# A change to a kernel

A Trainium2 kernel in Tile for eight cores. Each change is traced through the code before it is run; then its result is given, and at the end why.

## The inputs

From the reference program:

~~~python
D_MODEL = 1024
BATCH = 1
SEQ = 1024
DEPTH = 1
GRID_W = 64
CTX_LEN = 256
MLSTM_HEADS = 4
MLSTM_DH = 128
MLSTM_W = MLSTM_HEADS * MLSTM_DH
MLSTM_CHUNK = 64
QK_CONV = 3
N_GATES = 4 * MLSTM_HEADS
ATTN_HEADS = 8
KV_HEADS = 2
ATTN_DH = 64
ATTN_W = ATTN_HEADS * ATTN_DH
KV_W = KV_HEADS * ATTN_DH
GQA_GROUP = ATTN_HEADS // KV_HEADS
WINDOW = 128
ATTN_BLOCK = 128
ROPE_BASE = 10000.0
ROPE_AXIS_PAIRS = ATTN_DH // 4
MIX_W = MLSTM_W + ATTN_W
IN_SPLITS = (2 * MLSTM_W, 3 * MLSTM_W, 4 * MLSTM_W, 4 * MLSTM_W + N_GATES,
             4 * MLSTM_W + N_GATES + ATTN_W, 4 * MLSTM_W + N_GATES + ATTN_W + KV_W)
IN_COLS = 4 * MLSTM_W + N_GATES + ATTN_W + 2 * KV_W
D_FF = 2816
FFN_CONV = 3
EPS = 1e-6
kernel_name = 'hymba_mlstm_swa_convglu_dit'
_drawn_inputs = setup_float32
def setup_float32(seed: int = 0) -> dict:
    key = jax.random.key(0)
    ks = jax.random.split(key, 20)
    nrm = lambda k, shape, s: jax.random.normal(k, shape, jnp.float32) * s
    f_bias = jnp.linspace(3.0, 6.0, MLSTM_HEADS, dtype=jnp.float32)
    zero_h = jnp.zeros((MLSTM_HEADS,), jnp.float32)
    gate_base = jnp.stack([zero_h, f_bias, zero_h, f_bias]).reshape(-1)
    return {
        'x': nrm(ks[0], (BATCH, SEQ, D_MODEL), 1.0),
        'c': nrm(ks[1], (BATCH, D_MODEL), 1.0),
        'ctx': nrm(ks[2], (BATCH, CTX_LEN, D_MODEL), 1.0),
        'c_ctx': nrm(ks[3], (D_MODEL,), 1.0),
        'w_ada': nrm(ks[4], (DEPTH, D_MODEL, 6 * D_MODEL), 0.5 * D_MODEL ** -0.5),
        'b_ada': nrm(ks[5], (DEPTH, 6 * D_MODEL), 0.02),
        'norm_mix': 1.0 + nrm(ks[6], (DEPTH, D_MODEL), 0.02),
        'norm_ffn': 1.0 + nrm(ks[7], (DEPTH, D_MODEL), 0.02),
        'w_in': nrm(ks[8], (DEPTH, D_MODEL, IN_COLS), D_MODEL ** -0.5),
        'gate_b': gate_base[None, :] + nrm(ks[9], (DEPTH, N_GATES), 0.1),
        'qk_conv_w': nrm(ks[10], (DEPTH, QK_CONV, 2 * MLSTM_W), QK_CONV ** -0.5),
        'qk_conv_b': nrm(ks[11], (DEPTH, 2 * MLSTM_W), 0.02),
        'mlstm_norm': 1.0 + nrm(ks[12], (DEPTH, MLSTM_W), 0.02),
        'attn_sink': nrm(ks[13], (DEPTH, ATTN_HEADS), 0.5),
        'w_out': nrm(ks[14], (DEPTH, MIX_W, D_MODEL), MIX_W ** -0.5),
        'w_up': nrm(ks[15], (DEPTH, D_MODEL, 2 * D_FF), D_MODEL ** -0.5),
        'ffn_conv_w': nrm(ks[16], (DEPTH, FFN_CONV, D_FF), FFN_CONV ** -0.5),
        'ffn_conv_b': nrm(ks[17], (DEPTH, D_FF), 0.02),
        'w_down': nrm(ks[18], (DEPTH, D_FF, D_MODEL), D_FF ** -0.5),
        'final_norm': 1.0 + nrm(ks[19], (D_MODEL,), 0.02),
    }
def setup_float32(seed=0):
    import zlib
    import numpy as np
    out = dict(_drawn_inputs(seed))
    spreads = {}
    factors = {'ctx': 3.172,
     'norm_mix': 8.0,
     'norm_ffn': 8.0,
     'qk_conv_b': 173.944,
     'mlstm_norm': 32.398,
     'attn_sink': 8.0,
     'ffn_conv_b': 23.414,
     'final_norm': 22.655}
    for name, (base, spread) in spreads.items():
        noise = np.random.default_rng([zlib.crc32(name.encode()), seed]).standard_normal(out[name].shape)
        drawn = base * np.exp(spread * noise) if base else spread * noise
        out[name] = jnp.asarray(drawn.astype(out[name].dtype))
    for name, factor in factors.items():
        out[name] = (out[name] * factor).astype(out[name].dtype)
    return out
def setup_inputs():
    return {k: jnp.asarray(v).astype(jnp.bfloat16) for k, v in setup_float32(0).items()}
~~~

## The kernel

This version passes the check below. Parts that the changes do not touch are left out, as marked.

~~~python
import math
import numpy as np
from concourse import bass, mybir
from concourse.libnrt import PhysicalAddress, get_dma_mask_from_physical, logical_to_physical_core_id
FP = mybir.dt.float32
BF = mybir.dt.bfloat16
HF = mybir.dt.float16
AF = mybir.ActivationFunctionType
ALU = mybir.AluOpType
AX = mybir.AxisListType
GROUPS = [list(range(8))]
D = 1024
# ... lines 13 to 15 left out
NEG = -30000.0
LNC = math.log(0.25 * 128 ** -0.5)
# ... lines 18 to 20 left out
def _consts():
# ... lines 22 to 31 left out
    causal = np.where(a[:, None] <= a[None, :], 0.0, NEG)
    mprev = np.where(a[None, :] >= a[:, None], 0.0, NEG)
    mnext = np.where(a[None, :] <= a[:, None], 0.0, NEG)
    i2 = np.zeros((128, 128))
    for n in range(10):
        i2[n, n] = -1.0
        i2[32 + n, n] = -1.0
    cb = np.concatenate([i, jj, r, causal, mprev, mnext, i2, np.ones((128, 128))], 1).astype(bf)
# ... lines 40 to 49 left out
    rope = np.stack([cs, csf]).astype(np.float16)
    sp_ = np.zeros((2, 128, 128))
    for m in list(range(8)) + [14, 15]:
# ... lines 53 to 58 left out
    return cb, cf, rope, perm
def kernel(tc, ins, outs):
    nc = tc.nc
    v, s, g, pe, sp = nc.vector, nc.scalar, nc.gpsimd, nc.tensor, nc.sync
# ... lines 63 to 67 left out
    x, ctx, w_in = ins["x"], ins["ctx"], ins["w_in"]
    pid = sp.partition_id()
    dr = pid // 4
    hd = pid % 4
    gpid = g.partition_id()
    gdr = gpid // 4
    ghd = gpid % 4
# ... lines 75 to 86 stand in the diff
            return PS.tile([128, 512], BF, name="mmb", tag="mm")
        def big():
            return PS2.tile([128, 1024], FP, name="big")
        WU = 45056
        WID = [768, 640, 768, 640]
        BOF = [0]
        for b in range(8):
            BOF.append(BOF[-1] + 16 * WID[b // 2])
        wada = [ar.tile([128, 4, 768], BF, name=f"wada{i}", offset=i * 6144) for i in range(2)]
        xraw = [ar.tile([128, D], BF, name=f"xraw{i}", offset=12288 + 2048 * i) for i in range(2)]
        xhat = [ar.tile([128, D], HF, name=f"xhat{i}", offset=20480 + 2048 * i) for i in range(2)]
        hTc = ar.tile([128, 8, 256], HF, name="hTc", offset=24576)
        w_q = ar.tile([128, 8, 128], BF, name="w_q", offset=28672)
        w_k = ar.tile([128, 8, 128], BF, name="w_k", offset=30720)
        w_a = ar.tile([128, 8, 128], BF, name="w_a", offset=32768)
        w_t = ar.tile([128, 8, 194], BF, name="w_t", offset=34816)
        uq = ar.tile([128, 1026], HF, name="uq", offset=37920)
        uk = ar.tile([128, 1026], HF, name="uk", offset=40000)
        ukc = ar.tile([128, 258], HF, name="ukc", offset=42080)
        q_aug = ar.tile([64, 1024], HF, name="q_aug", offset=WU + BOF[5])
        k_aug = ar.tile([64, 1280], HF, name="k_aug", offset=WU + BOF[5] + 2048)
        ua = ar.tile([128, 1280], HF, name="ua", offset=WU + BOF[5] + 4608)
        qc = ar.tile([128, 1024], HF, name="qc", offset=WU + BOF[5] + 7168)
        hX = [ar.tile([128, 8, 4, 128], HF, name=f"hX{i}", offset=WU + BOF[6] + 8192 * i) for i in range(2)]
        cc2 = P.tile([128, 2, 8], BF, name="cc2")
        wav = ins["w_ada"][0].rearrange("(p j) c -> p j c", p=128)
        x_own = P.tile([128, D], BF, name="x_own")
        cb = P.tile([128, 1024], BF, name="cb")
        cf = P.tile([128, 384], FP, name="cf")
        permt = P.tile([128, 512], HF, name="permt")
        sv = P.tile([128, 128], BF, name="sv")
        sv2 = P.tile([128, 128], BF, name="sv2")
        rowv = P.tile([128, 4], BF, name="rowv")
        warm = P.tile([128, 1], FP, name="warm")
# ... lines 121 to 128 left out
        sp.dma_start(out=wada[0][:], in_=wav[:, 0:4, :])
        sp.dma_start(out=wada[1][:], in_=wav[:, 4:8, :])
        s.dma_start(out=cc2[:, 0], in_=ins["c"][0].rearrange("(p j) -> p j", p=128))
        s.dma_start(out=cc2[:, 1], in_=ins["c_ctx"][:].rearrange("(p j) -> p j", p=128))
        rows(s, sv, 0, ins["norm_mix"][0], 8)
        rows(s, sv, 108, ins["b_ada"][0], 6)
        sp.dma_start(out=x_own[:], in_=x[0, bass.ds(pid * 128, 128), :])
        sp.dma_start(out=cb[:], in_=cb_d[:, :])
        sp.dma_start(out=permt[:], in_=perm_d[bass.ds(dr, 1), :, :].rearrange("o p f -> (o p) f"))
        for n in range(2):
            sp.dma_start(out=xraw[n][:], in_=ctx[0, bass.ds((dr * (1 - 2 * n) + n) * 128, 128), :])
        sp.dma_start(out=w_t[:, :, 0:128], in_=wi[:, :, bass.ds(hd * 128 + 1024, 128)])
        sp.dma_start(out=w_t[:, :, 128:192], in_=wi[:, :, bass.ds(dr * 64 + 2704, 64)])
        sp.dma_start(out=w_t[:, :, 192:193], in_=wi[:, :, bass.ds(dr * 8 + hd + 2048, 1)])
        sp.dma_start(out=w_t[:, :, 193:194], in_=wi[:, :, bass.ds(dr * 8 + hd + 2052, 1)])
        sp.dma_start(out=w_k[:], in_=wi[:, :, bass.ds(hd * 128 + 512, 128)])
        sp.dma_start(out=cf[:], in_=cf_d[:, :])
        qkw = ins["qk_conv_w"][0].rearrange("t (a q) -> (t a) q", a=2)
        g.dma_start(out=sv2[8:14, :], in_=qkw[:, bass.ds(ghd * 128, 128)])
        g.dma_start(out=sv2[14:16, :], in_=ins["qk_conv_b"][0].rearrange("(a q) -> a q", a=2)[:, bass.ds(ghd * 128, 128)])
        gbv = ins["gate_b"][0].rearrange("(g h) -> g h", h=4)
        g.dma_start(out=rowv[0:1, 0:1], in_=ins["gate_b"][0:1, bass.ds(gdr * 8 + ghd, 1)])
        g.dma_start(out=rowv[0:1, 1:2], in_=ins["gate_b"][0:1, bass.ds(gdr * 8 + ghd + 4, 1)])
        g.dma_start(out=rowv[0:1, 2:3], in_=ins["attn_sink"][0:1, bass.ds(gpid, 1)])
        svf = P.tile([128, 128], BF, name="svf")
        v.memset(svf[:], 0.0)
        rows(g, svf, 8, ins["norm_ffn"][0], 8)
        rows(g, svf, 16, ins["ffn_conv_w"][0].rearrange("a b -> (a b)"), 66)
        rows(g, svf, 82, ins["ffn_conv_b"][0], 22)
        rows(g, svf, 104, ins["mlstm_norm"][0], 4)
        rows(g, sv2, 0, ins["final_norm"][:], 8)
        ident, jperm, rot, causal, mprev, mnext, i2, ones_b = (cb[:, 128 * i:128 * i + 128] for i in range(8))
        ident_f, tri_f, ones_f = (cf[:, 128 * i:128 * i + 128] for i in range(3))
        perm, svperm, identh, jh = (permt[:, 128 * i:128 * i + 128] for i in range(4))
        th = P.tile([128, 2, 8], FP, name="th")
        sc2 = P.tile([128, 2, 8], HF, name="sc2")
        s.activation(out=th[:], in_=cc2[:], func=AF.Tanh, scale=0.5)
        v.tensor_scalar(th[:], th[:], 0.5, 0.5, ALU.mult, ALU.add)
        v.tensor_tensor(sc2[:], th[:], cc2[:], ALU.mult)
        adap = mm()
        for i in range(6):
# ... lines 170 to 176 stand in the diff
        nmix, badaT = svT[:, 0:8], svT[:, 108:114]
        ada_s = P.tile([128, 12], FP, name="ada_s")
        v.tensor_tensor(ada_s[:].rearrange("p (i t) -> p i t", t=2), adap[:, 0:12].rearrange("p (i t) -> p i t", t=2),
                        badaT.unsqueeze(2).to_broadcast([128, 6, 2]), ALU.add)
        ada = P.tile([128, 8, 12], FP, name="ada")
# ... lines 182 to 187 left out
        mod = P.tile([128, 6, 8], FP, name="mod")
        v.scalar_tensor_tensor(mod[:, 0], adak(1, 0), 1.0, nmix, ALU.add, ALU.mult)
        v.tensor_copy(mod[:, 2], adak(0, 0))
        v.scalar_tensor_tensor(mod[:, 1], adak(1, 1), 1.0, nmix, ALU.add, ALU.mult)
        v.tensor_copy(mod[:, 3], adak(0, 1))
        nhalf = P.tile([128, 2], FP, name="nhalf")
        g.memset(nhalf[:], -0.5)
        mid = contextlib.ExitStack()
        M = mid.enter_context(tc.sbuf_pool(name="mid", bufs=1))
        junk = [ar.tile([128, D], BF, name=f"junk{i}", offset=WU + BOF[4] + 8192 + 2048 * i) for i in range(2)]
        stat = P.tile([128, 12], FP, name="stat")
        rst = P.tile([128, 12], FP, name="rst")
        def xnorm(src, dst, col, act):
            if act:
                s.activation(out=junk[0][:], in_=src[:], func=AF.Square, accum_out=stat[:, col:col + 1])
            else:
                v.scalar_tensor_tensor(junk[1][:], src[:], 1.0, src[:], ALU.mult, ALU.mult, accum_out=stat[:, col:col + 1])
            v.tensor_scalar(rst[:, col:col + 1], stat[:, col:col + 1], 1.0 / D, EPS, ALU.mult, ALU.add)
            g.tensor_tensor(rst[:, col:col + 1], rst[:, col:col + 1], nhalf[:, 0:1], ALU.pow)
            v.tensor_scalar(dst[:], src[:], rst[:, col:col + 1], None, ALU.mult)
        def modulate(out, in_, j, t, eng):
            if eng:
                v.tensor_scalar(out, in_, mod[:, t, j:j + 1], mod[:, 2 + t, j:j + 1], ALU.mult, ALU.add)
            else:
                s.activation(out=out, in_=in_, func=AF.Identity, scale=mod[:, t, j:j + 1], bias=mod[:, 2 + t, j:j + 1])
        xh_own = ar.tile([128, D], HF, name="xh_own", offset=16384)
        xnorm(x_own, xh_own, 10, True)
        xT = P.tile([128, 8, 128], BF, name="xT")
        ho = P.tile([128, 2, 8, 128], HF, name="ho")
        pps = [PS2.tile([128, 2, 512], HF, name="hop", tag="big") for _ in range(2)]
        for hf in range(2):
            for i in range(4):
                j = hf * 4 + i
                for o in range(2):
                    pe.transpose(pps[hf][:, o, 128 * i:128 * i + 128], xh_own[:, 128 * j:128 * j + 128], (identh, jh)[o])
        for hf in range(2):
# ... lines 224 to 227 left out
        with tc.collective(replica_groups=GROUPS, shared_outs=[hX[0][:], hX[1][:]], sems=2) as cc:
            for arm in tc.SwitchCoreId([mybir.EngineType.Pool], n=256):
                me = arm.logical % 8
                base = arm.logical - me
                for q in range(2):
                    tr = []
                    for d in range(8):
# ... lines 235 to 239 left out
                        tr.append(bass.RemoteDMATransfer(
                            dma_engine_mask=3 << e, srcs=[ho[:, o, 4 * q:4 * q + 4].rearrange("p a b -> p (a b)")],
                            dsts=[bass.Dst(hX[q][:, slot].rearrange("p a b -> p (a b)"), rid=pa.rid, pnc=pa.pnc,
                                           write_sem=cc.sems[q].sem)],
                            alu_op=bass.HOSTGEN_ALU_COPY))
# ... lines 245 to 247 left out
        for t, c0 in ((w_a, 0), (w_q, 0)):
            v.tensor_copy(t[:, 0, 0:1], ho[:, 0, 7, 0:1])
        sp.dma_start(out=w_a[:, :, 0:64], in_=wi[:, :, bass.ds(pid * 64 + 2064, 64)])
        sp.dma_start(out=w_a[:, :, 64:128], in_=wi[:, :, bass.ds(dr * 64 + 2576, 64)])
        sp.dma_start(out=w_q[:], in_=wi[:, :, bass.ds(hd * 128, 128)])
        rope = ar.tile([128, 2, 1024], HF, name="rope", offset=WU + BOF[3])
        sp.dma_start(out=rope[:].rearrange("p a b -> p (a b)"), in_=rope_d[bass.ds(dr, 1), :, :].rearrange("o p f -> (o p) f"))
        w_o = ar.tile([128, 8, 512], BF, name="w_o", offset=WU + BOF[4])
        sp.dma_start(out=w_o[:], in_=wi[:, :, 1536:2048])
        for n in range(2):
            xnorm(xraw[n], xhat[n], n, n == 0)
        for j2 in range(4):
            pp = mmh()
            for jj in range(2):
                for n in range(2):
                    pe.transpose(pp[:, 256 * jj + 128 * n:256 * jj + 128 * n + 128], xhat[n][:, 256 * j2 + 128 * jj:256 * j2 + 128 * jj + 128], perm)
            for jj in range(2):
                modulate(hTc[:, 2 * j2 + jj], pp[:, 256 * jj:256 * jj + 256], 2 * j2 + jj, 1, jj)
        def hsl(j, n):
# ... lines 267 to 281 stand in the diff
        nffn, fcw, fcb, mln = svF[:, 8:16], svF[:, 16:82], svF[:, 82:104], svF[:, 104:108]
        v1 = M.tile([128, 10, 129], HF, name="v1")
        va = M.tile([128, 10, 64], HF, name="va")
        gts = M.tile([128, 2, 10], FP, name="gts")
        g.memset(v1[:, :, 128:129], 1.0)
# ... lines 287 to 299 stand in the diff
            for i in range(2):
                n = 2 * n2 + i
                for j in range(8):
                    pe.matmul(pp[:, 194 * i:194 * i + 194], lhsT=hsl(j, n), rhs=w_t[:, j], start=(j == 0), stop=(j == 7))
            pv = pp[:, 0:388].rearrange("p (n c) -> p n c", n=2)
            s.copy(v1[:, 2 * n2:2 * n2 + 2, 0:128], pv[:, :, 0:128])
# ... lines 306 to 312 stand in the diff
            for i in range(4):
                j = hf * 4 + i
                pe.transpose(pp[:, 128 * i:128 * i + 128], x_own[:, 128 * j:128 * j + 128], ident)
            v.tensor_copy(xT[:, 4 * hf:4 * hf + 4].rearrange("p a b -> p (a b)"), pp[:])
        v.scalar_tensor_tensor(mod[:, 4], adak(4, 0), 1.0, nffn, ALU.add, ALU.mult)
        v.tensor_copy(mod[:, 5], adak(3, 0))
        gaf = P.tile([128, 2, 8], FP, name="gaf")
        v.tensor_copy(gaf[:, 0], adak(2, 0))
# ... lines 321 to 419 stand in the diff
        hb = P.tile([128, 2], FP, name="hb")
        v.tensor_scalar(hb[:], sv2T[:, 14:16], 0.5, None, ALU.mult)
        kc = M.tile([128, 1280], HF, name="kc")
        def conv(u, off, w, which, out):
            pp = mm()
            for i in range(3):
                pe.matmul(pp[:, 0:w], lhsT=dg[:, which * 3 + i], rhs=u[:, off + i:off + i + w], start=(i == 0), stop=(i == 2))
            tt = M.tile([128, 512], BF, name="ctmp", bufs=2)
# ... lines 428 to 482 stand in the diff
            for n in range(n0, min(9, n0 + 4)):
                pe.transpose(kp[:, 128 * (n - n0):128 * (n - n0) + 128], kc[:, 128 * n:128 * n + 128], identh)
            for n in range(n0, min(9, n0 + 4)):
                s.activation(out=kw[:, n], in_=kp[:, 128 * (n - n0):128 * (n - n0) + 128], func=AF.Identity, scale=wb[:, n:n + 1])
        qt = M.tile([128, 1024], HF, name="qt")
        sd = M.tile([128, 8, 128], BF, name="sd")
        for hf in range(2):
            v.tensor_tensor(qt[:, 512 * hf:512 * hf + 512], qc[:, 512 * hf:512 * hf + 512], ebc[:, 512 * hf:512 * hf + 512], ALU.mult)
            pp = mm()
# ... lines 492 to 495 left out
            v.tensor_tensor(sd[:, 4 * hf:4 * hf + 4].rearrange("p n t -> p (n t)"), pp[:],
                            dT[:, 4 * hf:4 * hf + 4].rearrange("p n t -> p (n t)"), ALU.mult)
        C = None
        for n in range(10):
            if n >= 2:
                m = n - 2
                hp = mm()
                pe.matmul(hp[:, 0:129], lhsT=sd[:, m], rhs=v1[:, n], start=True, stop=False)
                pe.matmul(hp[:, 0:129], lhsT=qt[:, 128 * m:128 * m + 128], rhs=Cb[:], start=False, stop=True)
                den = M.tile([128, 2], FP, name="den", bufs=2)
                v.tensor_scalar(den[:, 0:1], hp[:, 128:129], -1.0, emt[:, n:n + 1], ALU.mult, ALU.max)
                v.tensor_tensor(den[:, 0:1], den[:, 0:1], hp[:, 128:129], ALU.max)
                v.reciprocal(den[:, 1:2], den[:, 0:1])
                s.activation(out=ysend[:, m, 0:128], in_=hp[:, 0:128], func=AF.Identity, scale=den[:, 1:2])
            if n < 9:
                up = mm()
                pe.matmul(up[:, 0:129], lhsT=kw[:, n], rhs=v1[:, n], start=True, stop=True)
                Cn = M.tile([128, 129], FP, name="C", bufs=2)
                if n == 0:
                    v.tensor_copy(Cn[:], up[:, 0:129])
                else:
                    v.scalar_tensor_tensor(Cn[:], C[:], aa[:, n:n + 1], up[:, 0:129], ALU.mult, ALU.add)
                C = Cn
# ... lines 519 to 524 stand in the diff
            for j in range(8):
                pe.matmul(op[:, 128 * i:128 * i + 128], lhsT=w_o[:, j, 128 * i:128 * i + 128], rhs=ho[:, 0, j], start=(j == 0), stop=(j == 7))
        mlh = P.tile([128, 4], FP, name="mlh")
        v.tensor_scalar(mlh[:], mln, 0.5, None, ALU.mult)
        s.activation(out=og[:].rearrange("p a b -> p (a b)"), in_=op[:], func=AF.Tanh, scale=0.5)
# ... lines 530 to 551 stand in the diff
                me = arm.logical % 8
                base = arm.logical - me
                tr = []
                for d in range(8):
                    ph = logical_to_physical_core_id(base + d, arm.node_id_4)
# ... lines 557 to 560 left out
                    tr.append(bass.RemoteDMATransfer(
                        dma_engine_mask=3 << e, srcs=[ysend[:, src]],
                        dsts=[bass.Dst(r[:, me], rid=pa.rid, pnc=pa.pnc, write_sem=cc.sems[0].sem)],
                        alu_op=bass.HOSTGEN_ALU_COPY))
# ... lines 565 to 567 left out
        Fp_ = es.enter_context(tc.sbuf_pool(name="ffn", bufs=1, reuse_waits="tile"))
        y = Fp_.tile([128, 8, 128], BF, name="y", tag="Y")
        hp = mm()
        for h in range(4):
# ... lines 572 to 578 stand in the diff
                      start=True, stop=True)
        v.tensor_copy(y[:, 4:8].rearrange("p a b -> p (a b)"), ap_[:])
        sqh = Fp_.tile([128, 512], BF, name="sqh")
        s.activation(out=sqh[:], in_=hp[:], func=AF.Square)
        ssp = mm()
# ... lines 584 to 587 left out
        s.activation(out=rs[:], in_=ssp[:], func=AF.Ln, scale=1.0 / 128, bias=epsc[:])
        s.activation(out=rs[:], in_=rs[:], func=AF.Exp, scale=-0.5)
        yt = Fp_.tile([128, 512], FP, name="yt", tag="B")
        v.tensor_tensor(yt[:], hp[:], og[:].rearrange("p a b -> p (a b)"), ALU.mult)
        v.tensor_tensor(y[:, 0:4].rearrange("p a b -> p (a b)"), yt[:], rs[:], ALU.mult)
        x1 = Fp_.tile([128, 8, 128], FP, name="x1")
        sq1 = Fp_.tile([128, 8, 128], BF, name="sq1", tag="Cc")
        for hf in range(2):
            pp = mm()
            for i in range(4):
                d = hf * 4 + i
                for j in (4, 5, 6, 7, 0, 1, 2, 3):
                    pe.matmul(pp[:, 128 * i:128 * i + 128], lhsT=w_out[:, j, 128 * d:128 * d + 128], rhs=y[:, j], start=(j == 4), stop=(j == 3))
            for i in range(4):
                d = hf * 4 + i
                v.scalar_tensor_tensor(x1[:, d], pp[:, 128 * i:128 * i + 128], gaf[:, 0, d:d + 1], xT[:, d], ALU.mult, ALU.add)
            s.activation(out=sq1[:, 4 * hf:4 * hf + 4].rearrange("p a b -> p (a b)"),
                         in_=x1[:, 4 * hf:4 * hf + 4].rearrange("p a b -> p (a b)"), func=AF.Square)
        ssp = mm()
# ... lines 607 to 609 left out
        s.activation(out=rs1[:], in_=ssp[:, 0:128], func=AF.Ln, scale=1.0 / D, bias=epsc[:])
        s.activation(out=rs1[:], in_=rs1[:], func=AF.Exp, scale=-0.5)
        hx = Fp_.tile([128, 8, 130], HF, name="hx")
        t8 = Fp_.tile([128, 8, 128], FP, name="t8")
        v.tensor_tensor(t8[:], x1[:], rs1[:].unsqueeze(1).to_broadcast([128, 8, 128]), ALU.mult)
        for j in range(8):
            if j % 2:
                v.tensor_scalar(hx[:, j, 1:129], t8[:, j], mod[:, 4, j:j + 1], mod[:, 5, j:j + 1], ALU.mult, ALU.add)
            else:
                s.activation(out=hx[:, j, 1:129], in_=t8[:, j], func=AF.Identity, scale=mod[:, 4, j:j + 1], bias=mod[:, 5, j:j + 1])
        hs = Fp_.tile([128, 16], BF, name="hs")
        v.tensor_copy(hs[:, 0:8], hx[:, :, 1])
        v.tensor_copy(hs[:, 8:16], hx[:, :, 128])
        hal = Fp_.tile([128, 10, 16], BF, name="hal")
        v.memset(hal[:, 0:1], 0.0)
        v.memset(hal[:, 9:10], 0.0)
        with tc.collective(replica_groups=GROUPS, shared_outs=[hal[:, 1:9]], sems=1) as cc:
            inc = cc.remote_dma_broadcast_einops(hal[:, 1:9], hs[:], remote_sem=cc.sems[0], repeat="R p f -> S p R f")
# ... lines 628 to 634 stand in the diff
            b = max(k for k in range(4) if start[k] <= 128 * i)
            c0 = 128 * i - start[b]
            return w_up[2 * b + part][:, j, c0:c0 + 128]
        def up_val(i):
            pp = mm()
            for j in range(8):
                pe.matmul(pp[:, 0:128], lhsT=wslice(0, i, j), rhs=hx[:, j, 1:129], start=(j == 0), stop=(j == 7))
            s.copy(val[:, i], pp[:, 0:128])
        def up_a(i):
            pp = mm()
            for j in range(8):
                pe.matmul(pp[:, 0:130], lhsT=wslice(1, i, j), rhs=hx[:, j, :], start=(j == 0), stop=(j == 7))
            t0 = Fp_.tile([128, 128], FP, name="t0", bufs=3)
            s.activation(out=t0[:], in_=pp[:, 0:128], func=AF.Identity, scale=fcw[:, i:i + 1], bias=fcb[:, i:i + 1])
            t1 = Fp_.tile([128, 128], FP, name="t1", bufs=3)
            v.scalar_tensor_tensor(t1[:], pp[:, 1:129], fcw[:, 22 + i:23 + i], t0[:], ALU.mult, ALU.add)
            t2 = Fp_.tile([128, 128], FP, name="t2", bufs=3)
            v.scalar_tensor_tensor(t2[:], pp[:, 2:130], fcw[:, 44 + i:45 + i], t1[:], ALU.mult, ALU.add)
            t3 = Fp_.tile([128, 128], BF, name="t3", bufs=3)
            s.activation(out=t3[:], in_=t2[:], func=AF.Gelu_apprx_tanh)
            v.tensor_tensor(gg[:, i], t3[:], val[:, i], ALU.mult)
# ... lines 656 to 665 left out
        for d in range(8):
            v.tensor_scalar(fn[:, d], ident, sv2T[:, d:d + 1], None, ALU.mult)
        ssp = mm()
        outp = big()
        for d in range(8):
            pp = mm()
            for i in range(NF):
                pe.matmul(pp[:, 0:128], lhsT=w_dn[i // 11][:, i % 11, 128 * d:128 * d + 128], rhs=gg[:, i], start=(i == 0), stop=(i == NF - 1))
            v.scalar_tensor_tensor(x2[:, d], pp[:, 0:128], gaf[:, 1, d:d + 1], x1[:, d], ALU.mult, ALU.add)
# ... lines 675 to 699 left out
        sp.dma_start(out=ov[:, 0:4], in_=gout[:, 0:4])
        sp.dma_start(out=ov[:, 4:8], in_=gout[:, 4:8])
~~~

## The check

Each version is built for the chip and then run in the instruction-level simulator with its race detector on. The run must end, and the outputs must be finite and agree with the reference within bounds. A version can fail by a data race, a semaphore race, a deadlock, NaN or inf, wrong values, a read of memory that it has not written, or a refusal by the build. The simulator fills memory that was never written with NaN and refuses most reads of bytes that still belong to an earlier tile. Tile gives a tile its slot at its first write; tiles of one tag take their slots in the order in which the code first writes them, while other ready work may be reordered; a deadlock over slots is found when the kernel is built.

## Change 1, to the kernel above

~~~diff
--- before.py
+++ after.py
@@ -75,12 +75,16 @@
     import contextlib
     es = contextlib.ExitStack()
     with es:
+        es.enter_context(tc.manual_schedule(engines={mybir.EngineType.SP}))
         ar = es.enter_context(tc.sbuf_pool(name="arena", bufs=1))
         P = es.enter_context(tc.sbuf_pool(name="persist", bufs=1))
-        PS = es.enter_context(tc.psum_pool(name="ps", bufs=4))
+        PS = es.enter_context(tc.psum_pool(name="ps", bufs=3))
+        PS1 = es.enter_context(tc.psum_pool(name="ps1", bufs=1))
         PS2 = es.enter_context(tc.psum_pool(name="ps2", bufs=2))
         def mm():
             return PS.tile([128, 512], FP, name="mm")
+        def sm():
+            return PS1.tile([128, 512], FP, name="sm")
         def mmh():
             return PS.tile([128, 512], HF, name="mmh", tag="mm")
         def mmb():
@@ -170,7 +174,7 @@
             for j in range(8):
                 pe.matmul(adap[:, 2 * i:2 * i + 2], lhsT=wada[j // 4][:, j % 4, i * 128:(i + 1) * 128],
                           rhs=sc2[:, :, j], start=(j == 0), stop=(j == 7))
-        svp = mm()
+        svp = sm()
         pe.matmul(svp[:, 0:128], lhsT=sv[:], rhs=ident, start=True, stop=True)
         svT = P.tile([128, 128], FP, name="svT")
         v.tensor_copy(svT[:], svp[:, 0:128])
@@ -267,15 +271,15 @@
             return hTc[:, j, 128 * n:128 * n + 128] if n < 2 else hX[j // 4][:, n - 2, j % 4]
         def hblk(j, hf):
             return hX[j // 4][:, 4 * hf:4 * hf + 4, j % 4]
-        rowp = mm()
+        rowp = sm()
         pe.matmul(rowp[:, 0:4], lhsT=ones_b, rhs=rowv[:], start=True, stop=True)
         rowb = P.tile([128, 4], FP, name="rowb")
         v.tensor_copy(rowb[:], rowp[:, 0:4])
-        sv2p = mm()
+        sv2p = sm()
         pe.matmul(sv2p[:, 0:128], lhsT=sv2[:], rhs=svperm, start=True, stop=True)
         sv2T = P.tile([128, 16], FP, name="sv2T")
         v.tensor_copy(sv2T[:], sv2p[:, 0:16])
-        svfp = mm()
+        svfp = sm()
         pe.matmul(svfp[:, 0:128], lhsT=svf[:], rhs=ident, start=True, stop=True)
         svF = P.tile([128, 128], FP, name="svF")
         v.tensor_copy(svF[:], svfp[:, 0:128])
@@ -287,13 +291,17 @@
         for t, w in ((uq, 1026), (uk, 1026), (ukc, 258)):
             g.memset(t[:, 0:1], 0.0)
             g.memset(t[:, w - 1:w], 0.0)
-        def project(wt, hf):
+        def project(wt):
+            pp = big()
+            for hf in range(2):
+                for j in range(8):
+                    pe.matmul(pp[:, 512 * hf:512 * hf + 512].rearrange("p (a b) -> p a b", a=4), lhsT=wt[:, j], rhs=hblk(j, hf),
+                              start=(j == 0), stop=(j == 7))
+            return pp
+        def project_ctx(wt):
             pp = mm()
             for j in range(8):
-                if hf < 0:
-                    pe.matmul(pp[:, 0:256], lhsT=wt[:, j], rhs=hTc[:, j], start=(j == 0), stop=(j == 7))
-                else:
-                    pe.matmul(pp[:].rearrange("p (a b) -> p a b", a=4), lhsT=wt[:, j], rhs=hblk(j, hf), start=(j == 0), stop=(j == 7))
+                pe.matmul(pp[:, 0:256], lhsT=wt[:, j], rhs=hTc[:, j], start=(j == 0), stop=(j == 7))
             return pp
         def tokmajor(n2):
             pp = mm()
@@ -306,7 +314,7 @@
             v.tensor_copy(va[:, 2 * n2:2 * n2 + 2, :], pv[:, :, 128:192])
             v.tensor_copy(gts[:, :, 2 * n2:2 * n2 + 2].rearrange("p g n -> p n g"), pv[:, :, 192:194])
         tokmajor(0)
-        pp = project(w_k, -1)
+        pp = project_ctx(w_k)
         s.copy(ukc[:, 1:257], pp[:, 0:256])
         for hf in range(2):
             pp = mmb()
@@ -321,99 +329,22 @@
         v.tensor_copy(gaf[:, 1], adak(5, 0))
         for n2 in range(1, 5):
             tokmajor(n2)
-        pp = project(w_a, -1)
+        pp = project_ctx(w_a)
         v.tensor_copy(k_aug[0:64, 0:256], pp[64:128, 0:256])
-        z = M.tile([128, 10], FP, name="z")
-        az = M.tile([128, 10], FP, name="az")
-        lsf = M.tile([128, 10], FP, name="lsf")
-        v.tensor_scalar(z[:], gts[:, 1], rowb[:, 1:2], None, ALU.add)
-        v.scalar_tensor_tensor(az[:], z[:], -1.0, z[:], ALU.mult, ALU.max)
-        s.activation(out=az[:], in_=az[:], func=AF.Exp, scale=-1.0)
-        s.activation(out=az[:], in_=az[:], func=AF.Ln, bias=1.0)
-        v.scalar_tensor_tensor(lsf[:], z[:], 0.0, az[:], ALU.min, ALU.subtract)
-        zero11 = M.tile([128, 11], FP, name="zero11")
-        v.memset(zero11[:], 0.0)
-        pre = M.tile([128, 11], FP, name="pre")
-        v.memset(pre[:, 0:1], 0.0)
-        v.tensor_tensor_scan(pre[:, 1:11], lsf[:], zero11[:, 0:10], 0.0, ALU.add, ALU.add)
-        Fp = mm()
-        pe.matmul(Fp[:, 0:10], lhsT=tri_f, rhs=lsf[:], start=True, stop=False)
-        pe.matmul(Fp[:, 0:10], lhsT=ones_f, rhs=pre[:, 0:10], start=False, stop=True)
-        F = M.tile([128, 10], FP, name="F")
-        v.tensor_copy(F[:], Fp[:, 0:10])
-        gp = M.tile([128, 128], FP, name="gp")
-        v.memset(gp[:], 0.0)
-        v.scalar_tensor_tensor(gp[:, 0:10], gts[:, 0], rowb[:, 0:1], F[:], ALU.add, ALU.subtract)
-        gT = mm()
-        pe.transpose(gT[:, 0:128], gp[:], ident_f)
-        mrow = M.tile([128, 128], FP, name="mrow")
-        gTs = M.tile([128, 128], FP, name="gTs")
-        v.tensor_copy(gTs[:], gT[:, 0:128])
-        v.tensor_tensor_scan(mrow[:], gTs[:], gTs[:], -3.0e38, ALU.max, ALU.max)
-        dcm = M.tile([128, 10], FP, name="dcm")
-        v.tensor_scalar(dcm[:], ident_f[:, 0:10], mrow[:, 127:128], None, ALU.mult)
-        cmp_ = mm()
-        pe.matmul(cmp_[:, 0:10], lhsT=ones_f, rhs=dcm[:], start=True, stop=True)
-        cms = M.tile([128, 10], FP, name="cms")
-        v.tensor_copy(cms[:], cmp_[:, 0:10])
-        mh = M.tile([128, 11], FP, name="mh")
-        v.memset(mh[:, 0:1], 0.0)
-        v.tensor_tensor_scan(mh[:, 1:11], cms[:], cms[:], 0.0, ALU.max, ALU.max)
-        mhd = M.tile([128, 10], FP, name="mhd")
-        mhc = M.tile([128, 1], FP, name="mhc")
-        v.scalar_tensor_tensor(mhd[:], mh[:, 0:10], 1.0, ident_f[:, 0:10], ALU.mult, ALU.mult, accum_out=mhc[:])
-        mrel = M.tile([128, 128], FP, name="mrel")
-        v.tensor_scalar(mrel[:], mrow[:], mhc[:], 0.0, ALU.subtract, ALU.max)
-        hilo = M.tile([128, 128], BF, name="hilo")
-        v.memset(hilo[:], 0.0)
-        v.tensor_copy(hilo[0:32, :], mrel[0:32, :])
-        v.tensor_tensor(hilo[32:64, :], mrel[0:32, :], hilo[0:32, :], ALU.subtract)
-        mrT = mm()
-        pe.transpose(mrT[:, 0:128], mrel[:], ident_f)
-        emt = M.tile([128, 10], FP, name="emt")
-        v.tensor_tensor(emt[:], F[:], mh[:, 0:10], ALU.add)
-        v.tensor_tensor(emt[:], mrT[:, 0:10], emt[:], ALU.add)
-        lnc = P.tile([128, 1], FP, name="lnc")
-        v.memset(lnc[:], LNC)
-        db = M.tile([128, 10], FP, name="db")
-        wb = M.tile([128, 10], FP, name="wb")
-        aa = M.tile([128, 10], FP, name="aa")
-        v.scalar_tensor_tensor(db[:], gp[:, 0:10], LNC, mh[:, 0:10], ALU.add, ALU.subtract)
-        v.tensor_tensor(wb[:], gp[:, 0:10], mh[:, 1:11], ALU.subtract)
-        v.tensor_tensor(aa[:], mh[:, 0:10], mh[:, 1:11], ALU.subtract)
-        s.activation(out=emt[:], in_=emt[:], func=AF.Exp, scale=-1.0)
-        s.activation(out=wb[:], in_=wb[:], func=AF.Exp, bias=lnc[:])
-        s.activation(out=aa[:], in_=aa[:], func=AF.Exp)
-        sel = M.tile([128, 8, 128], BF, name="sel")
-        v.tensor_copy(sel[:], i2[:, 2:10].unsqueeze(2).to_broadcast([128, 8, 128]))
-        ebc = M.tile([128, 1024], BF, name="ebc")
-        dT = M.tile([128, 8, 128], BF, name="dT")
-        for hf in range(2):
-            ep = mm()
-            for i in range(4):
-                n = hf * 4 + i
-                pe.matmul(ep[:, 128 * i:128 * i + 128], lhsT=sel[:, n], rhs=hilo[:], start=True, stop=True)
-            s.activation(out=ebc[:, hf * 512:hf * 512 + 512], in_=ep[:], func=AF.Exp)
-            dp = mm()
-            for i in range(4):
-                n = hf * 4 + i
-                pe.matmul(dp[:, 128 * i:128 * i + 128], lhsT=sel[:, n], rhs=hilo[:], start=True, stop=False)
-                pe.matmul(dp[:, 128 * i:128 * i + 128], lhsT=ident, rhs=causal, start=False, stop=True)
-            for i in range(4):
-                n = hf * 4 + i
-                s.activation(out=dT[:, n], in_=dp[:, 128 * i:128 * i + 128], func=AF.Exp, bias=db[:, n + 2:n + 3])
+        pp = project(w_a)
+        rp = big()
         for hf in range(2):
             c0 = 512 * hf
-            pp = project(w_a, hf)
-            s.copy(ua[:, c0:c0 + 512], pp[:])
-            rp = mm()
-            pe.matmul(rp[:], lhsT=rot, rhs=ua[:, c0:c0 + 512], start=True, stop=True)
-            t1 = M.tile([128, 512], HF, name="rt1", bufs=2)
-            t2 = M.tile([128, 512], HF, name="rt2", bufs=2)
-            v.tensor_tensor(t1[:], ua[:, c0:c0 + 512], rope[:, 0, c0:c0 + 512], ALU.mult)
-            v.tensor_tensor(t2[:], rp[:], rope[:, 1, c0:c0 + 512], ALU.mult)
-            v.tensor_tensor(q_aug[:, c0:c0 + 512], t1[0:64], t2[0:64], ALU.add)
-            v.tensor_tensor(k_aug[:, 256 + c0:768 + c0], t1[64:128], t2[64:128], ALU.add)
+            s.copy(ua[:, c0:c0 + 512], pp[:, c0:c0 + 512])
+            pe.matmul(rp[:, c0:c0 + 512], lhsT=rot, rhs=ua[:, c0:c0 + 512], start=True, stop=True)
+        t1 = M.tile([128, 1024], HF, name="rt1")
+        t2 = M.tile([128, 1024], HF, name="rt2")
+        for hf in range(2):
+            c0 = 512 * hf
+            v.tensor_tensor(t1[:, c0:c0 + 512], ua[:, c0:c0 + 512], rope[:, 0, c0:c0 + 512], ALU.mult)
+            v.tensor_tensor(t2[:, c0:c0 + 512], rp[:, c0:c0 + 512], rope[:, 1, c0:c0 + 512], ALU.mult)
+            v.tensor_tensor(q_aug[:, c0:c0 + 512], t1[0:64, c0:c0 + 512], t2[0:64, c0:c0 + 512], ALU.add)
+            v.tensor_tensor(k_aug[:, 256 + c0:768 + c0], t1[64:128, c0:c0 + 512], t2[64:128, c0:c0 + 512], ALU.add)
         dg = M.tile([128, 6, 128], BF, name="dg")
         for i in range(6):
             v.tensor_scalar(dg[:, i], ident, sv2T[:, 8 + i:9 + i], None, ALU.mult)
@@ -428,55 +359,98 @@
             s.activation(out=tt[:, 0:w], in_=pp[:, 0:w], func=AF.Tanh, scale=0.5, bias=hb[:, which:which + 1])
             v.tensor_scalar(tt[:, 0:w], tt[:, 0:w], 1.0, None, ALU.add)
             v.scalar_tensor_tensor(out, pp[:, 0:w], sv2T[:, 14 + which:15 + which], tt[:, 0:w], ALU.add, ALU.mult)
-        for hf in range(2):
-            pp = project(w_k, hf)
-            s.copy(uk[:, 1 + 512 * hf:513 + 512 * hf], pp[:])
-        for hf in range(2):
-            pp = project(w_q, hf)
-            s.copy(uq[:, 1 + 512 * hf:513 + 512 * hf], pp[:])
+        pp = project(w_k)
+        s.copy(uk[:, 1:513], pp[:, 0:512])
+        v.tensor_copy(uk[:, 513:1025], pp[:, 512:1024])
+        pp = project(w_q)
+        s.copy(uq[:, 1:513], pp[:, 0:512])
+        v.tensor_copy(uq[:, 513:1025], pp[:, 512:1024])
         conv(ukc, 0, 256, 1, kc[:, 0:256])
         for hf in range(2):
             conv(uk, 512 * hf, 512, 1, kc[:, 256 + 512 * hf:768 + 512 * hf])
         for hf in range(2):
             conv(uq, 512 * hf, 512, 0, qc[:, 512 * hf:512 + 512 * hf])
+        with tc.high_priority():
+            z = M.tile([128, 10], FP, name="z")
+            az = M.tile([128, 10], FP, name="az")
+            lsf = M.tile([128, 10], FP, name="lsf")
+            v.tensor_scalar(z[:], gts[:, 1], rowb[:, 1:2], None, ALU.add)
+            v.scalar_tensor_tensor(az[:], z[:], -1.0, z[:], ALU.mult, ALU.max)
+            s.activation(out=az[:], in_=az[:], func=AF.Exp, scale=-1.0)
+            s.activation(out=az[:], in_=az[:], func=AF.Ln, bias=1.0)
+            v.scalar_tensor_tensor(lsf[:], z[:], 0.0, az[:], ALU.min, ALU.subtract)
+            zero11 = M.tile([128, 11], FP, name="zero11")
+            v.memset(zero11[:], 0.0)
+            pre = M.tile([128, 11], FP, name="pre")
+            v.memset(pre[:, 0:1], 0.0)
+            v.tensor_tensor_scan(pre[:, 1:11], lsf[:], zero11[:, 0:10], 0.0, ALU.add, ALU.add)
+            Fp = sm()
+            pe.matmul(Fp[:, 0:10], lhsT=tri_f, rhs=lsf[:], start=True, stop=False)
+            pe.matmul(Fp[:, 0:10], lhsT=ones_f, rhs=pre[:, 0:10], start=False, stop=True)
+            F = M.tile([128, 10], FP, name="F")
+            v.tensor_copy(F[:], Fp[:, 0:10])
+            gp = M.tile([128, 128], FP, name="gp")
+            v.memset(gp[:], 0.0)
+            v.scalar_tensor_tensor(gp[:, 0:10], gts[:, 0], rowb[:, 0:1], F[:], ALU.add, ALU.subtract)
+            gT = sm()
+            pe.transpose(gT[:, 0:128], gp[:], ident_f)
+            mrow = M.tile([128, 128], FP, name="mrow")
+            gTs = M.tile([128, 128], FP, name="gTs")
+            v.tensor_copy(gTs[:], gT[:, 0:128])
+            v.tensor_tensor_scan(mrow[:], gTs[:], gTs[:], -3.0e38, ALU.max, ALU.max)
+            dcm = M.tile([128, 10], FP, name="dcm")
+            v.tensor_scalar(dcm[:], ident_f[:, 0:10], mrow[:, 127:128], None, ALU.mult)
+            cmp_ = sm()
+            pe.matmul(cmp_[:, 0:10], lhsT=ones_f, rhs=dcm[:], start=True, stop=True)
+            cms = M.tile([128, 10], FP, name="cms")
+            v.tensor_copy(cms[:], cmp_[:, 0:10])
+            mh = M.tile([128, 11], FP, name="mh")
+            v.memset(mh[:, 0:1], 0.0)
+            v.tensor_tensor_scan(mh[:, 1:11], cms[:], cms[:], 0.0, ALU.max, ALU.max)
+            mhd = M.tile([128, 10], FP, name="mhd")
+            mhc = M.tile([128, 1], FP, name="mhc")
+            v.scalar_tensor_tensor(mhd[:], mh[:, 0:10], 1.0, ident_f[:, 0:10], ALU.mult, ALU.mult, accum_out=mhc[:])
+            mrel = M.tile([128, 128], FP, name="mrel")
+            v.tensor_scalar(mrel[:], mrow[:], mhc[:], 0.0, ALU.subtract, ALU.max)
+            hilo = M.tile([128, 128], BF, name="hilo")
+            v.memset(hilo[:], 0.0)
+            v.tensor_copy(hilo[0:32, :], mrel[0:32, :])
+            v.tensor_tensor(hilo[32:64, :], mrel[0:32, :], hilo[0:32, :], ALU.subtract)
+            mrT = sm()
+            pe.transpose(mrT[:, 0:128], mrel[:], ident_f)
+            emt = M.tile([128, 10], FP, name="emt")
+            v.tensor_tensor(emt[:], F[:], mh[:, 0:10], ALU.add)
+            v.tensor_tensor(emt[:], mrT[:, 0:10], emt[:], ALU.add)
+            lnc = P.tile([128, 1], FP, name="lnc")
+            v.memset(lnc[:], LNC)
+            db = M.tile([128, 10], FP, name="db")
+            wb = M.tile([128, 10], FP, name="wb")
+            aa = M.tile([128, 10], FP, name="aa")
+            v.scalar_tensor_tensor(db[:], gp[:, 0:10], LNC, mh[:, 0:10], ALU.add, ALU.subtract)
+            v.tensor_tensor(wb[:], gp[:, 0:10], mh[:, 1:11], ALU.subtract)
+            v.tensor_tensor(aa[:], mh[:, 0:10], mh[:, 1:11], ALU.subtract)
+            s.activation(out=emt[:], in_=emt[:], func=AF.Exp, scale=-1.0)
+            s.activation(out=wb[:], in_=wb[:], func=AF.Exp, bias=lnc[:])
+            s.activation(out=aa[:], in_=aa[:], func=AF.Exp)
+            sel = M.tile([128, 8, 128], BF, name="sel")
+            v.tensor_copy(sel[:], i2[:, 2:10].unsqueeze(2).to_broadcast([128, 8, 128]))
+            ebc = M.tile([128, 1024], BF, name="ebc")
+            dT = M.tile([128, 8, 128], BF, name="dT")
+            for hf in range(2):
+                ep = mm()
+                for i in range(4):
+                    n = hf * 4 + i
+                    pe.matmul(ep[:, 128 * i:128 * i + 128], lhsT=sel[:, n], rhs=hilo[:], start=True, stop=True)
+                s.activation(out=ebc[:, hf * 512:hf * 512 + 512], in_=ep[:], func=AF.Exp)
+                dp = mm()
+                for i in range(4):
+                    n = hf * 4 + i
+                    pe.matmul(dp[:, 128 * i:128 * i + 128], lhsT=sel[:, n], rhs=hilo[:], start=True, stop=False)
+                    pe.matmul(dp[:, 128 * i:128 * i + 128], lhsT=ident, rhs=causal, start=False, stop=True)
+                for i in range(4):
+                    n = hf * 4 + i
+                    s.activation(out=dT[:, n], in_=dp[:, 128 * i:128 * i + 128], func=AF.Exp, bias=db[:, n + 2:n + 3])
         ysend = P.tile([128, 8, 192], BF, name="ysend")
-        for n in range(8):
-            sc_ = big()
-            q = q_aug[:, 128 * n:128 * n + 128]
-            lo = 0 if n else 128
-            hi = 640 if n < 7 else 512
-            pe.matmul(sc_[:, lo:lo + 256], lhsT=q, rhs=k_aug[:, 0:256], start=True, stop=True)
-            if n:
-                pe.matmul(sc_[:, 256:384], lhsT=q, rhs=k_aug[:, 128 + 128 * n:256 + 128 * n], start=True, stop=False)
-                pe.matmul(sc_[:, 256:384], lhsT=ident, rhs=mprev, start=False, stop=True)
-            pe.matmul(sc_[:, 384:512], lhsT=q, rhs=k_aug[:, 256 + 128 * n:384 + 128 * n], start=True, stop=True)
-            if n < 7:
-                pe.matmul(sc_[:, 512:640], lhsT=q, rhs=k_aug[:, 384 + 128 * n:512 + 128 * n], start=True, stop=False)
-                pe.matmul(sc_[:, 512:640], lhsT=ident, rhs=mnext, start=False, stop=True)
-            st = M.tile([128, 4], FP, name="ast", bufs=4)
-            v.tensor_reduce(st[:, 0:1], sc_[:, lo:hi], AX.X, ALU.max)
-            v.tensor_scalar(st[:, 1:2], st[:, 0:1], rowb[:, 2:3], -1.0, ALU.max, ALU.mult)
-            pr = M.tile([128, 640], HF, name="pr", bufs=2)
-            s.activation(out=pr[:, lo:hi], in_=sc_[:, lo:hi], func=AF.Exp, bias=st[:, 1:2], accum_out=st[:, 2:3])
-            s.activation(out=st[:, 3:4], in_=rowb[:, 2:3], func=AF.Exp, bias=st[:, 1:2])
-            v.tensor_tensor(st[:, 2:3], st[:, 2:3], st[:, 3:4], ALU.add)
-            v.reciprocal(st[:, 3:4], st[:, 2:3])
-            ptp = PS.tile([128, 1024], HF, name="ptp", tag="mm")
-            for c0 in range(lo, hi, 128):
-                pe.transpose(ptp[:, c0:c0 + 128], pr[:, c0:c0 + 128], identh)
-            pt = M.tile([128, 640], HF, name="pt", bufs=2)
-            md = lo + (hi - lo) // 256 * 128
-            v.tensor_copy(pt[:, lo:md], ptp[:, lo:md])
-            s.copy(pt[:, md:hi], ptp[:, md:hi])
-            yp = mm()
-            cl = list(range(lo, hi, 128))
-            for i, c0 in enumerate(cl):
-                if c0 - lo < 256:
-                    key = (c0 - lo) // 128
-                else:
-                    key = 2 + n + (c0 - 384) // 128
-                pe.matmul(yp[:, 0:64], lhsT=pt[:, c0:c0 + 128], rhs=va[:, key], start=(i == 0), stop=(i == len(cl) - 1))
-            v.tensor_scalar(ysend[:, n, 128:192], yp[:, 0:64], st[:, 3:4], None, ALU.mult)
         kw = M.tile([128, 9, 128], BF, name="kw")
         for n0 in range(0, 9, 4):
             kp = mmh()
@@ -519,6 +493,43 @@
                 if n >= 1:
                     Cb = M.tile([128, 129], BF, name="Cb", bufs=2)
                     g.tensor_copy(Cb[:], C[:])
+        for n in range(8):
+            sc_ = big()
+            q = q_aug[:, 128 * n:128 * n + 128]
+            lo = 0 if n else 128
+            hi = 640 if n < 7 else 512
+            pe.matmul(sc_[:, lo:lo + 256], lhsT=q, rhs=k_aug[:, 0:256], start=True, stop=True)
+            if n:
+                pe.matmul(sc_[:, 256:384], lhsT=q, rhs=k_aug[:, 128 + 128 * n:256 + 128 * n], start=True, stop=False)
+                pe.matmul(sc_[:, 256:384], lhsT=ident, rhs=mprev, start=False, stop=True)
+            pe.matmul(sc_[:, 384:512], lhsT=q, rhs=k_aug[:, 256 + 128 * n:384 + 128 * n], start=True, stop=True)
+            if n < 7:
+                pe.matmul(sc_[:, 512:640], lhsT=q, rhs=k_aug[:, 384 + 128 * n:512 + 128 * n], start=True, stop=False)
+                pe.matmul(sc_[:, 512:640], lhsT=ident, rhs=mnext, start=False, stop=True)
+            st = M.tile([128, 4], FP, name="ast", bufs=4)
+            v.tensor_reduce(st[:, 0:1], sc_[:, lo:hi], AX.X, ALU.max)
+            v.tensor_scalar(st[:, 1:2], st[:, 0:1], rowb[:, 2:3], -1.0, ALU.max, ALU.mult)
+            pr = M.tile([128, 640], HF, name="pr", bufs=2)
+            s.activation(out=pr[:, lo:hi], in_=sc_[:, lo:hi], func=AF.Exp, bias=st[:, 1:2], accum_out=st[:, 2:3])
+            s.activation(out=st[:, 3:4], in_=rowb[:, 2:3], func=AF.Exp, bias=st[:, 1:2])
+            v.tensor_tensor(st[:, 2:3], st[:, 2:3], st[:, 3:4], ALU.add)
+            v.reciprocal(st[:, 3:4], st[:, 2:3])
+            ptp = PS.tile([128, 1024], HF, name="ptp", tag="mm")
+            for c0 in range(lo, hi, 128):
+                pe.transpose(ptp[:, c0:c0 + 128], pr[:, c0:c0 + 128], identh)
+            pt = M.tile([128, 640], HF, name="pt", bufs=2)
+            md = lo + (hi - lo) // 256 * 128
+            v.tensor_copy(pt[:, lo:md], ptp[:, lo:md])
+            s.copy(pt[:, md:hi], ptp[:, md:hi])
+            yp = sm()
+            cl = list(range(lo, hi, 128))
+            for i, c0 in enumerate(cl):
+                if c0 - lo < 256:
+                    key = (c0 - lo) // 128
+                else:
+                    key = 2 + n + (c0 - 384) // 128
+                pe.matmul(yp[:, 0:64], lhsT=pt[:, c0:c0 + 128], rhs=va[:, key], start=(i == 0), stop=(i == len(cl) - 1))
+            v.tensor_scalar(ysend[:, n, 128:192], yp[:, 0:64], st[:, 3:4], None, ALU.mult)
         og = P.tile([128, 4, 128], BF, name="og")
         op = mm()
         for i in range(4):
@@ -530,22 +541,32 @@
         for i in range(4):
             v.tensor_scalar(og[:, i], og[:, i], 1.0, mlh[:, i:i + 1], ALU.add, ALU.mult)
         w_out = ar.tile([128, 8, D], BF, name="w_out", offset=WU + BOF[8])
-        sp.dma_start(out=w_out[:], in_=ins["w_out"][0].rearrange("(j p) c -> p j c", p=128))
         w_up = []
+        wov = ins["w_out"][0].rearrange("(j p) c -> p j c", p=128)
         wuv = ins["w_up"][0].rearrange("(j p) c -> p j c", p=128)
+        wdv = ins["w_down"][0].rearrange("(i p) c -> p i c", p=128)
+        w_dn = [ar.tile([128, 11, D], BF, name=f"w_dn{b}", offset=b * 22528) for b in range(2)]
         start = [0, 768, 1408, 2176]
         for b in range(8):
+            w_up.append(ar.tile([128, 8, WID[b // 2]], BF, name=f"w_up{b}", offset=WU + BOF[b]))
+        bulk = []
+        def chained(out, in_, after=None):
+            i = sp.dma_start(out=out, in_=in_)
+            deps = [bulk[-2].ins.name] if len(bulk) >= 2 else []
+            if after is not None:
+                deps.append(after.ins.name)
+            for nm in deps:
+                tc.add_manual_dep(i.ins, nm, mybir.DependencyInfo(mybir.DependencyClass.Sync, mybir.DependencyReason.DATA))
+            bulk.append(i)
+        def load_up(b, after=None):
             w = WID[b // 2]
             c0 = start[b // 2] + (DFF if b % 2 == 0 else 0)
-            t = ar.tile([128, 8, w], BF, name=f"w_up{b}", offset=WU + BOF[b])
-            sp.dma_start(out=t[:], in_=wuv[:, :, c0:c0 + w])
-            w_up.append(t)
-        w_dn = []
-        wdv = ins["w_down"][0].rearrange("(i p) c -> p i c", p=128)
-        for b in range(2):
-            t = ar.tile([128, 11, D], BF, name=f"w_dn{b}", offset=b * 22528)
-            sp.dma_start(out=t[:], in_=wdv[:, 11 * b:11 * b + 11, :])
-            w_dn.append(t)
+            for hf in range(2):
+                chained(w_up[b][:, 4 * hf:4 * hf + 4], wuv[:, 4 * hf:4 * hf + 4, c0:c0 + w], after)
+        for hf in range(2):
+            chained(w_out[:, 4 * hf:4 * hf + 4], wov[:, 4 * hf:4 * hf + 4])
+        for b in range(5):
+            load_up(b)
         r = P.tile([128, 8, 192], BF, name="r")
         with tc.collective(replica_groups=GROUPS, shared_outs=[r[:]], sems=1) as cc:
             for arm in tc.SwitchCoreId([mybir.EngineType.Pool], n=256):
@@ -572,7 +593,8 @@
             pe.matmul(hp[:, 128 * h:128 * h + 128], lhsT=r[:, h, 0:128], rhs=ident, start=True, stop=False)
             pe.matmul(hp[:, 128 * h:128 * h + 128], lhsT=r[:, 4 + h, 0:128], rhs=jperm, start=False, stop=True)
         ra = Fp_.tile([128, 8, 64], BF, name="ra")
-        v.tensor_copy(ra[:], r[:, :, 128:192])
+        got = v.tensor_copy(ra[:], r[:, :, 128:192])
+        load_up(5, got)
         ap_ = mm()
         for h in range(4):
             pe.matmul(ap_[:, 128 * h:128 * h + 128], lhsT=ra[:, 2 * h:2 * h + 2].rearrange('p a b -> p (a b)'), rhs=(ident if h < 2 else jperm),
@@ -628,7 +650,13 @@
             cc.wait_inc(cc.sems[0], inc, acquire=[hal[:, 1:9]])
         pv_ = v.partition_id()
         v.tensor_copy(hx[:, :, 0], hal[:, bass.ds(pv_, 1), 8:16].rearrange("p o f -> p (o f)"))
-        v.tensor_copy(hx[:, :, 129], hal[:, bass.ds(pv_ + 2, 1), 0:8].rearrange("p o f -> p (o f)"))
+        halo = v.tensor_copy(hx[:, :, 129], hal[:, bass.ds(pv_ + 2, 1), 0:8].rearrange("p o f -> p (o f)"))
+        load_up(6, halo)
+        load_up(7)
+        for b in range(2):
+            for c0 in range(0, 11, 3):
+                c1 = min(11, c0 + 3)
+                chained(w_dn[b][:, c0:c1], wdv[:, 11 * b + c0:11 * b + c1, :])
         val = Fp_.tile([128, NF, 128], BF, name="val")
         gg = Fp_.tile([128, NF, 128], BF, name="gg")
         def wslice(part, i, j):
~~~

### Trace

1. The diff, hunk by hunk.
   - Pools: SP enters `manual_schedule`; `PS` goes from 4 to 3 buffers; the new `PS1` has 1 buffer, reached by `sm()`.
   - `svp`, `rowp`, `sv2p` and `svfp` move from tag mm to sm.
   - `project` now fills one `big()` tile in two halves; `project_ctx` keeps the context case in `mm()`.
   - The gate chain moves out of its place; the rotary code uses a `big()` tile `rp` and [128,1024] `rt1`, `rt2`.
   - The `uk` and `uq` copies are split between ScalarE and VectorE; the gate chain reappears under `high_priority`; attention leaves.
   - Attention reappears after the recurrence, with `yp` in sm.
   - Weight loads are cut into pieces, chained by manual dependencies, and partly issued after `got` and `halo`.

2. PSUM space. `PS` holds 3 banks and `PS1` holds 1. `PS2` holds 2 tiles of 1024 fp32, 4096 bytes, so 4 banks. The total is 8, and 8 banks exist. `ptp` is [128,1024] HF, 2048 bytes, one bank. It fits exactly.

3. Can three mm slots be too few? `adap` is live until `ada_s`; `svp`, which was written beside it, is now in sm. In `up_val`, `up_a`, `conv` and `tokmajor`, one tile is written and read before it is dropped. In the recurrence, `hp` and `up` have readers that do not await a later mm tile, except through `Cb`, which comes from the preceding `up`. The widest printed place is after the exchange: `hp`, then `ap_`, then `ssp`. `hp` is held until `yt`, and `ssp` needs only `sqh`. Three slots cover all three. In the last printed loop `pp` cycles through the slots. The tail lines 675 to 699 are left out. No printed place needs a fourth.

4. Can the single sm slot form a cycle? The order is `svp`, `rowp`, `sv2p`, `svfp`, `Fp`, `gT`, `cmp_`, `mrT`, then eight `yp`. Each is copied or consumed before its successor depends on it: `F` copies `Fp` before `gp`, `gTs` copies `gT` before `dcm`, and `cms` copies `cmp_` before `mh`. `mrT` is read by `v.tensor_tensor(emt[:], mrT[:, 0:10], emt[:], ALU.add)`, which needs `F` and `mh` only. `yp` of n=0 waits for that, then each `yp` for the scaling of the previous one. No reader awaits a later sm tile.

5. Can the `big` tag wait on itself? The order is two `hop`, `w_a` projection, `rp`, `w_k`, `w_q`, eight `sc_`, `outp`. The `w_a` tile frees after its two `s.copy` into `ua`. `rp` needs only those copies and is freed by the two `t2` products. `w_k` then takes a slot, and its readers are the two copies into `uk`. Each `sc_` is read by the reduce and by the Exp. The chain advances.

6. Accumulation in `project`. For hf=0 the eight matmuls write columns 0 to 511, bank 0; for hf=1, columns 512 to 1023, bank 1. `start=(j == 0)` appears once in each. The Trainium skill's PSUM page says a first matmul clears bits over its own 2 KiB bank only, so half 0 survives. The `rp` halves also lie in separate banks. ScalarE reads bank 0 of the `w_k` tile and VectorE bank 1; that page finds different banks clean.

7. Indices and legality. `uk[:, 1:513]` and `uk[:, 513:1025]` cover 1024 columns; 0 and 1025 stay zero from the memsets. `conv` at off 512 reads up to column 1025. `uk[:, 513:]` starts at an odd element, 2-byte aligned, which suffices in SBUF. `q_aug` inputs `t1[0:64]` and `t2[0:64]` share a start partition, as do the 64:128 pair. `rt1` grows from 1024 to 2048 bytes but drops from 2 buffers to 1, so space is equal.

8. Are names defined before use after the moves? `gts` and `rowb` come from the token-major part and `rowp`. `wb` is written before `kw`; `ebc` and `dT` before `qt` and `sd`; `aa` and `emt` before the recurrence. `ysend` is created before the recurrence writes columns 0:128; attention writes 128:192 afterwards and the sends follow both. `va` is complete after `tokmajor(4)`.

9. Does `high_priority` cross a tag order? `ep` and `dp` are mm tiles written after the conv tiles. First writes of one tag stay in code order, so they follow conv. The conv tiles need projections, `dg` and `hb`, none of which depends on the gate chain. No loop arises. Attention's `ptp` tiles follow all recurrence tiles, and the recurrence does not read attention.

10. Arena overlaps. `BOF` runs 0, 12288, 24576, 34816, 45056, 57344, 69632, 79872, 90112. `w_up3` covers `rope`; `w_up4` covers `w_o` and `junk`; `w_up5` covers `q_aug`, `k_aug`, `ua`, `qc`; `w_up6` and `w_up7` cover `hX`; `w_dn` covers bytes 0 to 45056. Can a load land while old data is still read? The tiles are created early, but the slot comes at first write, which waits for the overlapped tiles' readers. `w_up5` is moreover issued after `got`, behind attention through `ysend` and the exchange. The same tracking covers the rest.

11. Can SP in code order deadlock? Before the exchange it issues `w_out` and `w_up0` to `w_up4`, needing the release of `rope`, `w_o` and `junk`. Those readers, including the `op` matmuls, precede in code and need no later SP load. Then `load_up(5, got)` waits for `r`. The sends use Pool and `ysend`, with no later SP load among their inputs. `load_up(6, halo)` waits for `hal`, whose producers use `w_out` and `y`. The up projection comes afterwards. No wait points forward.

12. The chain. Piece k depends on piece k-2: `w_out` makes pieces 0 and 1, `w_up0` to `w_up4` pieces 2 to 11, `w_up5` 12 and 13, `w_up6` and `w_up7` 14 to 17, `w_dn` 18 to 25. All edges go backward. `w_dn` ranges 0:3, 3:6, 6:9, 9:11 cover 11 rows; halves 0:4 and 4:8 cover each `w_up`. Column start keeps `DFF` for even b, so `wslice` finds the same weights. The call passes no `reason`; whether that keyword may be omitted does not show in the printed lines.

13. Forecast. No printed fault was found. The riskiest new access is the bulk load over `q_aug`, `k_aug` and `qc` by `w_up5`, closed by `load_up(5, got)` together with the overlap release. Residual risk lies in the builder's handling of manual order and in the left-out tail. The version is expected to pass.

Verdict before the run: it passes the check (chance of passing: 82 in 100).

### Result

The version passed the check.

## Why change 1 passed

A near version deadlocked:

~~~text
concourse.bass_interp.DeadlockException: Deadlock detected!
Tile sm_232 (needed by I-233, InstMatmult from kernel.py::178) is waiting for a slot of tag 'sm' (without tag= or offset=, a tile's tag is its name) of pool 'ps1' (bufs=1); all of that tag's slots are held by sm_183.
Tile mmh_846 (needed by I-847, InstMatmult from kernel.py::267) is waiting for a slot of tag 'mm' of pool 'ps' (bufs=3); all of that tag's slots are held by mmh_825, mmh_832, mmh_839.
If the tiles on a line above must be live at the same time, raise bufs= for their tag or give some of them another tag.
[cut]
~~~

From that version to this one:

~~~diff
--- before.py
+++ after.py
@@ -170,5 +170,5 @@
         v.tensor_scalar(th[:], th[:], 0.5, 0.5, ALU.mult, ALU.add)
         v.tensor_tensor(sc2[:], th[:], cc2[:], ALU.mult)
-        adap = sm()
+        adap = mm()
         for i in range(6):
             for j in range(8):
~~~

The place that the near version breaks is the single `sm` slot at its first handover. `adap` is written before `svp` and is still read after it: `v.tensor_tensor(ada_s[:]..., adap[:, 0:12]..., badaT...)` takes `badaT` from `svT`, and `svT` is copied out of `svp`. So `adap` and `svp` must be live together. With `PS1` at `bufs=1` that is possible only because `adap = mm()` stays in the three-slot tag while `svp = sm()` takes the single one.

The near version differs in that line alone, `adap = sm()`. Its message says `sm_232`, needed by a matmul, waits for the slot held by `sm_183`. These are `svp` and `adap`: by the hunk headers line 178 is the `svp` matmul, and `adap` is the only sm tile written before it. `svp` waits for `adap`'s release, and `adap`'s last read waits for `svp`. The mm line of the message, with `mmh_825`, `mmh_832` and `mmh_839` holding the slots, likely follows: those tiles are drained by `modulate`, which needs `mod`, which needs `nmix` from `svT` and the gathered `ada_s`.

The rule comes from the message: tiles that must be live at the same time need separate slots or tags. The later sm tiles obey it, since `F`, `gTs` and `cms` copy each out before the next depends on it.

The trace in hindsight. Step 3 decided it: "`adap` is live until `ada_s`; `svp`, which was written beside it, is now in sm" names the two tiles that must coexist and the tags that keep them apart. Step 4 supports it by walking the sm order from `svp` to the eight `yp`; that order has 16 tiles, and no reader in it waits for a later one. Steps 2, 6 and 12 recount correctly: 8 banks, separate banks for the halves, pieces 0 to 25.



Step 3 leaned on the left-out tail after `outp`, and step 12 left open whether `reason` may be omitted. The result settles both doubts for the build and the simulator, along with the builder's handling of the manual SP order raised in step 13; no run on the chip is shown.

To carry over. When PSUM tiles are moved to a tag with one buffer, check for each tile whether it has a read that needs a value computed from any later tile of that tag; such a pair, as long as the code keeps that order, needs a raised `bufs=` for the tag or different tags, as the message puts it.
